# A change to a kernel

A Trainium2 kernel in raw Bass. Each change is traced through the code before it is run; then its result is given, and at the end why.

## The inputs

From the reference program:

~~~python
D_MODEL = 1024
BATCH = 1
SEQ = 256
DEPTH = 2
M_HEADS = 4
M_HEAD_DIM = 128
M_WIDTH = M_HEADS * M_HEAD_DIM
M_CONV = 4
M_CHUNK = 128
M_INIT = -1e30
ROPE_DIM = 64
ROPE_THETA = 10000.0
S_HEADS = 8
S_HEAD_DIM = ROPE_DIM
S_WIDTH = S_HEADS * S_HEAD_DIM
S_KV_RANK = 256
IDX_HEADS = 4
IDX_DIM = ROPE_DIM
IDX_TOPK_MAX = 256
S_QBLOCK = 64
DA_HEADS = 4
DA_HEAD_DIM = ROPE_DIM
DA_V_DIM = 2 * DA_HEAD_DIM
DA_WIDTH = DA_HEADS * DA_V_DIM
DA_QBLOCK = 128
N_BRANCH = 3
BRANCH_WIDTH = 512
FF_DIM = ((8 * D_MODEL + 3 * 256 - 1) // (3 * 256)) * 256
EPS = 1e-6
_SEG_SIZES = (
    2 * M_WIDTH,
    M_WIDTH,
    M_WIDTH,
    2 * M_HEADS,
    S_WIDTH,
    S_KV_RANK,
    IDX_HEADS * IDX_DIM,
    IDX_DIM,
    IDX_HEADS,
    2 * DA_HEADS * DA_HEAD_DIM,
    2 * DA_HEADS * DA_HEAD_DIM,
    DA_WIDTH,
    N_BRANCH * D_MODEL,
)
IN_COLS = sum(_SEG_SIZES)
RET_HEADS = 4
RET_QK_DIM = D_MODEL // RET_HEADS
RET_V_DIM = 2 * RET_QK_DIM
RET_V_TOTAL = RET_HEADS * RET_V_DIM
def setup_inputs(seed=0):
    out = dict(first_inputs(seed))
    for name, value in second_inputs(seed + 1).items():
        if name != "x":
            out[name + "_2"] = value
    return out
def setup_inputs(seed=0):
    import zlib
    import numpy as np
    out = dict(_drawn_inputs(seed))
    spreads = {}
    factors = {'b_gate': 2.691,
     'dsa_kv_norm_g': 3.349,
     'dsa_q_norm_g': 3.19,
     'dsa_k_norm_g': 8.0,
     'norm_ffn0_2': 3.4,
     'norm_final_2': 22.844,
     'norm_mix0_2': 4.488,
     'norm_mix1_2': 8.0,
     'norm_ffn1_2': 64.0}
    for name, (base, spread) in spreads.items():
        noise = np.random.default_rng([zlib.crc32(name.encode()), seed]).standard_normal(out[name].shape)
        drawn = base * np.exp(spread * noise) if base else spread * noise
        out[name] = __import__('jax').numpy.asarray(drawn.astype(out[name].dtype))
    for name, factor in factors.items():
        out[name] = (out[name] * factor).astype(out[name].dtype)
    return out
~~~

## The kernel

This version passes the check below. Parts that the changes do not touch are left out, as marked.

~~~python
import math
from contextlib import ExitStack
import numpy as np
import concourse.bass as bass
from concourse import mybir
F32 = mybir.dt.float32
F32R = mybir.dt.float32r
I32 = mybir.dt.int32
ALU = mybir.AluOpType
ACT = mybir.ActivationFunctionType
AX = mybir.AxisListType
P = 128
D = 1024
KT = D // P
SEQ = 256
TT = SEQ // P
DEPTH = 2
HALF = 512
# ... lines 19 to 27 left out
C_QK, C_V, C_O, C_IF = 0, 1024, 1536, 2048
C_SQ, C_CKV, C_IQ, C_IK, C_IW, C_DQ, C_DK, C_DV, C_G = 2056, 2568, 2824, 3080, 3144, 3148, 3660, 4172, 4684
IN_COLS = 7756
# ... lines 31 to 34 left out
UNIT = 2048
RING = 6
SPLITS = 4
HALVES = 4
LAYER_HALVES = DEPTH * KT
LAYER_COLUMNS = 16
# ... lines 41 to 46 left out
ZW = IN_COLS - C_O
# ... lines 48 to 63 left out
        self.name, self.sem = name, sem
        self.marked, self.seen = 0, {}
    def tick(self, n=1):
        self.marked += n
        return n
# ... lines 69 to 80 left out
def build(nc, a, out):
    ctx = ExitStack()
    with ctx:
        def sb(name, shape, dt=F32):
            return ctx.enter_context(nc.sbuf_tensor(name, shape, dt))
# ... lines 86 to 95 left out
        with ExitStack() as room:
            ring_low = room.enter_context(nc.sbuf_tensor("ring_low", [P, RING, UNIT], F32R))
        ring = sb("ring", [P, RING, UNIT])
# ... lines 99 to 101 left out
        with ExitStack() as room:
            ybuf_tmp_high = room.enter_context(nc.sbuf_tensor("ybuf_tmp_high", [P, 3 * 4 * SEQ + 4 * HALF], F32R))
# ... lines 104 to 113 left out
        hsum = sb("hsum", [P, 4, 80])
        kA, kB, kY = 0, 50, 66
# ... lines 116 to 137 left out
        with ExitStack() as mixers:
            def mx(name, shape):
                return mixers.enter_context(nc.sbuf_tensor(name, shape, F32))
# ... lines 141 to 153 left out
        with ExitStack() as ffns:
            def fx(name, shape, dt=F32R):
                return ffns.enter_context(nc.sbuf_tensor(name, shape, dt))
            parts = fx("parts", [P, 2, KT + 4, SEQ])
            split = fx("split", [P, SPLITS, 2, UNIT])
        late_halves = [oT_high[:, KT:2 * KT, :].rearrange("p k t -> p (k t)"), ybuf_tmp_high[:, 0:UNIT],
                       ybuf_tmp_high[:, 3 * 4 * SEQ:3 * 4 * SEQ + UNIT],
# ... lines 161 to 164 left out
        def overlay(name, skip, shape, dt=F32):
            with ExitStack() as room:
                if skip:
                    room.enter_context(nc.sbuf_tensor(name + "_skip", [P, skip // 4], F32))
                return room.enter_context(nc.sbuf_tensor(name, shape, dt))
        K = 1024
        xparts = overlay("xparts", 0, [P, 2, KT, SEQ], F32R)
        merged_parts = [overlay("merged_high", 4 * K, [P, KT, SEQ], F32R), overlay("merged_low", 16 * K, [P, KT, SEQ], F32R)]
        halves = overlay("halves", 24 * K, [P, HALVES, 2, UNIT // 2], F32R)
        rw = overlay("ret_weights", 16 * K, [P, RH, 384])
        rg = overlay("ret_gate", 56 * K, [P, RH, TT, HALF])
        oT_low = overlay("oT_low", 56 * K, [P, 2 * KT, SEQ], F32R)
        rv = overlay("ret_v", 72 * K, [P, TT, 4 * HALF])
        yparts = overlay("yparts", 56 * K, [P, 2, KT, SEQ], F32R)
        cC = overlay("conv_c", 72 * K, [P, KT, SEQ])
        cu = overlay("conv_u", 80 * K, [P, KT, SEQ])
        at_tile = 4 * ZW
# ... lines 182 to 194 stand in the diff
        def zc(tt, col, n):
            return zt[:, tt, col - C_O:col - C_O + n]
        ident = const[:, K_ID:K_ID + P]
# ... lines 198 to 207 left out
        loaded = [signal(f"weights_loaded{i}") for i in range(RING)]
# ... lines 209 to 224 left out
        column_high = signal("column_unit_high")
        column_low = signal("column_unit_low")
# ... lines 227 to 267 left out
        unit_of_column, column_read, column_free = [], [], []
        def unit_k(w, col, n, kh):
            return w[kh * HALF:(kh + 1) * HALF, col:col + n].rearrange("(k p) c -> p k c", p=P)
        def unit_r(w, r):
            return w[r * 256:(r + 1) * 256, :].rearrange("(k p) c -> p k c", p=P)
        def place(n, shape):
            k, c = shape
            return ring[:, n % RING, 0:k * c].rearrange("p (k c) -> p k c", k=k)
        def place_split(m, shape):
            k, c = shape
            return [split[:, split_place(m), i, 0:k * c].rearrange("p (k c) -> p k c", k=k) for i in range(2)]
        def half_of(n, j, by_column):
            if by_column:
                return place(n, (KT, 256))[:, :, j * P:(j + 1) * P]
            return ring[:, n % RING, j * (UNIT // 2):(j + 1) * (UNIT // 2)]
        def half_place(h):
            return (h if h < LAYER_HALVES + RET_HALVES else h + 2) % HALVES
        def place_half(h, by_column):
            if h < LAYER_HALVES:
                whole = [late_halves[h % HALVES][:, i * (UNIT // 2):(i + 1) * (UNIT // 2)] for i in range(2)]
# ... lines 288 to 298 stand in the diff
        z_v, z_o = (C_V, 512), (C_O, 512)
        z_if_sq, z_ckv, z_index, z_dq, z_dk, z_dv = [(C_IF + 440 * i, min(440, C_G - C_IF - 440 * i)) for i in range(6)]
        def score_bank(j):
            return (0, P, range(j, 8, 2)) if j < 2 else (1, SEQ, range(j // 4 * 4 + j % 2, j // 4 * 4 + 4, 2))
# ... lines 303 to 314 left out
        def _(eng):
# ... lines 316 to 325 left out
            place_free = {}
            def take(shape):
                n = issued[0]
                issued[0] += 1
                eng.wait_ge(loaded[n % RING].sem, 16 * (n // RING + 1))
                return place(n, shape)
            def take_split(shape):
                issued[0] += 1
                n_split[0] += 1
                unit_of_split.append(issued[0] - 1)
                unit_read.append((low_made, n_split[0]))
                eng.wait_ge(low_made.sem, n_split[0])
                return place_split(n_split[0] - 1, shape)
# ... lines 339 to 341 left out
            def take_half(j, by_column):
# ... lines 343 to 346 left out
                unit_of_half.append((issued[0] - 1, j, by_column))
                if len(half_free) <= h:
                    half_free.append(half_read[h - HALVES])
                if j == 1:
                    unit_read.append((half_low, h + 1))
                eng.wait_ge(half_low.sem, h + 1)
                return place_half(h, by_column)
# ... lines 354 to 367 stand in the diff
                half_read.append((sig or used, (sig or used).marked))
            def free_bank(b):
                for sig, token in last.pop(b, []):
                    eng.wait_ge(sig.sem, token)
            def fill(pool):
                i = turn.get(pool, 0)
# ... lines 374 to 377 left out
            def hand(ins, b, who):
                sig, banks = (for_act, act_banks) if who == "act" else (for_dve, dve_banks)
                ins.then_inc(sig.sem, sig.tick())
                banks.append(b)
# ... lines 382 to 385 left out
            def mm(o, l, r, first, final, **kw):
                return nc.tensor.matmul(o, l, r, start=first, stop=final, **kw)
            def point(name):
                points.setdefault(name, []).append(
                    {act_freed.name: for_act.marked, dve_freed.name: for_dve.marked})
            def read(ins, units):
                if ins is not None:
# ... lines 393 to 396 left out
            def columns_done(sig, units):
                read_by(sig, units)
                column_read.extend([(sig, sig.marked)] * units)
            def split_done(sig, units):
                split_read.extend([(sig, sig.marked)] * units)
            def mm3(o, l, r, first, final):
                mm(o, l(0), r(0), first, False)
                mm(o, l(0), r(1), False, False)
                return mm(o, l(1), r(0), False, final)
            def transposes(src_of, n_src, who, pool=ALL, rows=P):
# ... lines 407 to 513 left out
            def chunk_tiles(n, bias=None):
                views = [take((4, n)), take((4, n))]
                for tt in range(TT):
                    b = fill(ALL)
                    if bias is not None:
                        mm(bank[b][:, 0:n], bias_row[:, bias:bias + 1].broadcast_to([P, P]), bias_parts[:, 0:n], True, False)
                    for k in range(KT):
                        ins = mm(bank[b][:, 0:n], xn_tile(k, tt), views[k // 4][:, k % 4, :],
                                 k == 0 and bias is None, k == KT - 1)
# ... lines 523 to 526 left out
            def chunk(n):
                for _ in chunk_tiles(n):
# ... lines 529 to 533 left out
            def split_chunk(n, part, bias=None):
                b = [fill(ALL) for _ in range(TT)]
                for u in range(2):
                    if bias is not None and u == 0:
                        for tt in range(TT):
                            mm(bank[b[tt]][:, 0:n], bias_row[:, bias:bias + 1].broadcast_to([P, P]), bias_parts[:, 0:n],
                               True, False)
                    w = take_column((4, n))
                    ins = []
# ... lines 543 to 549 stand in the diff
                        columns_done(used, 1)
                    else:
                        hand(ins[3], b[0], "act")
                        hand(ins[7], b[1], "act")
                        columns_done(for_act, 1)
                    yield
            def split_feature_major(who):
                w = [take_column((4, 512)) for _ in range(2)]
                for fp in range(2):
                    b = fill(ALL)
# ... lines 560 to 566 stand in the diff
            def feature_major(who, tiles=4):
                views = [take((4, 512)), take((4, 512))]
                for fp in range(2):
                    b = fill(ALL)
                    for f in range(2):
                        for k in range(KT):
                            c = (2 * fp + f) * P
                            ins = mm(bank[b][:, f * SEQ:(f + 1) * SEQ], views[k // 4][:, k % 4, c:c + P],
# ... lines 575 to 577 left out
            def tiles(body, big):
                if big is None:
# ... lines 580 to 584 left out
            def gate_or_up(n, who, big=None, between=None):
                b = [fill(LOW), fill(LOW)]
                shape = (4, 512) if n == 512 else (8, 256)
                for first in range(0, KT, shape[0]):
                    w = take_split(shape)
                    def body(tt):
                        c = slice(tt * P, (tt + 1) * P)
                        ins = []
                        for k in range(first, first + shape[0]):
                            input_ready(k)
                            ins.append(mm3(bank[b[tt]][:, 0:n], lambda i: parts[:, i, k, c],
                                           lambda i: w[i][:, k - first, :], k == 0, k == KT - 1))
                        return ins
                    if between is not None and first == 0:
# ... lines 599 to 603 left out
                    if first + shape[0] < KT:
# ... lines 605 to 670 left out
            def layer(li):
# ... lines 672 to 690 left out
                def gates(branch):
                    for _ in gate_tiles(branch):
                        pass
# ... lines 694 to 756 left out
                def branch(br):
                    eng.wait_ge(act_freed.sem, pe.point("branch", act_freed))
                    views = [take((2, 1024)), take((2, 1024))]
# ... lines 760 to 783 left out
                for j in range(6):
                    tt, _, hs = score_bank(j)
# ... lines 786 to 994 left out
            def combine(big, ends=False):
# ... lines 996 to 1002 left out
                with eng.If(big):
                    for out in outs:
                        product(1, out, first=True, final=False)
                        product(0, out, first=False, final=True).then_inc(for_dve.sem, 1)
# ... lines 1007 to 1043 left out
        def _(eng):
# ... lines 1045 to 1047 left out
            def A(out, in_, func, **kw):
                return nc.scalar.activation(out, in_, func, **kw)
# ... lines 1050 to 1057 left out
            def roots(o, i):
                eng.wait_ge(mean_sq.sem, act.next(mean_sq))
                A(o, i, ACT.Sqrt).then_inc(root.sem, root.tick())
            def evac_features(gain, dst, pairs):
                for kp in pairs:
                    b = take()
                    for j in range(2):
                        k = 2 * kp + j
                        g = 1.0 if gain is None else gcol[:, gain + k:gain + k + 1]
                        ins = A(dst[:, k, :], b[:, j * SEQ:(j + 1) * SEQ], ACT.Copy, scale=g)
# ... lines 1068 to 1070 left out
            def square(order):
                for tt, h in order:
# ... lines 1073 to 1075 left out
                    unread = tmp[:, 2 * h + tt, :] if order is BY_HALF else xs[:, tt, c]
                    ins = A(unread, x[:, tt, c], ACT.Square, accum_out=xhalf[:, h, tt:tt + 1])
                points_x[0] = True
                ins.then_inc(squares.sem, squares.tick())
            def norm_root(order=BY_TILE):
                square(order)
                roots(xsum[:, 2, :], xsum[:, 1, :])
            def highs(gain, dst=parts, pairs=range(4)):
                for kp in pairs:
                    b = take()
                    for j in range(2):
                        k = 2 * kp + j
                        ins = A(dst[:, 0, k, :], b[:, j * SEQ:(j + 1) * SEQ], ACT.Copy,
# ... lines 1089 to 1091 left out
            def half_highs(count):
                for _ in range(count):
# ... lines 1094 to 1096 left out
                    eng.wait_ge(loaded[n % RING].sem, 16 * (n // RING + 1))
                    sig, value = half_free[h]
                    eng.wait_ge(sig.sem, value)
                    A(place_half(h, by_column)[0], half_of(n, j, by_column),
                      ACT.Copy).then_inc(half_high.sem, half_high.tick())
            nth_column = [0]
            def column_highs(count):
                for _ in range(count):
                    c = nth_column[0]
                    nth_column[0] += 1
                    n, size = unit_of_column[c]
# ... lines 1108 to 1115 stand in the diff
            def norm(gain, evacuate=None, order=BY_TILE):
                norm_root(order)
                eng.wait_ge(rstd_dve.sem, act.next(rstd_dve))
                A(xs[:, 1, :], x[:, 1, :], ACT.Copy, scale=xsum[:, 3, 1:2]).then_inc(xs_act.sem, xs_act.tick())
                if evacuate is None:
# ... lines 1121 to 1124 left out
            def expert_high(units, first=dense_splits):
                for _ in range(units):
                    n, m = unit_of_split[nth_split[0]], nth_split[0]
                    nth_split[0] += 1
                    eng.wait_ge(loaded[n % RING].sem, 16 * (n // RING + 1))
                    if m - SPLITS >= first:
                        sig, value = split_read[m - SPLITS]
                        eng.wait_ge(sig.sem, value)
                    A(split[:, split_place(m), 0, :], ring[:, n % RING, :],
                      ACT.Copy).then_inc(high_act.sem, high_act.tick())
            def gated(n, normed=True):
                for tt in (1, 0):
                    b = take()
                    ins = A(sg[:, tt, 0:n], b[:, 0:n], ACT.Silu, scale=1.0 if normed else xsum[:, 3, tt:tt + 1])
                    ins.then_inc(act_freed.sem, act_freed.tick())
            def hidden_high(n, late):
                for tt in (1, 0):
                    copy(hidden(0, late)[:, 0:n // P, tt * P:(tt + 1) * P],
                         view=lambda b: b[:, 0:n].rearrange("p (f t) -> p f t", t=P))
            def ffn_act(groups, gain, first):
                ups = [group_units(i, groups)[0] for i in range(len(groups))]
                downs = [n // 256 for _, n in groups]
                total = units_of(groups)
                def highs_to(count):
                    count = first + min(count, total)
                    expert_high(max(0, count - nth_split[0]), first)
# ... lines 1151 to 1154 left out
                roots(xsum[:, 2, :], xsum[:, 1, :])
# ... lines 1156 to 1165 left out
                assert nth_split[0] == first + total
            def experts_act():
                for e in range(NE):
# ... lines 1169 to 1181 left out
                    bs = [take() for _ in range(4)]
                    for i, b in enumerate(bs):
                        h = i % 2
                        A(ysb[:, 1 - i // 2, h * HALF:(h + 1) * HALF], b[:, :],
                          ACT.Copy).then_inc(act_freed.sem, act_freed.tick())
            def layer(li):
# ... lines 1188 to 1190 left out
                for i in range(2):
                    A(mix_high[i][:, :, :], xnT[:, 4 * i:4 * i + 4, :], ACT.Copy).then_inc(mix_high_made.sem, mix_high_made.tick())
                column_highs(2)
                for c in range(4):
                    copy(cpad[:, 2 * c:2 * c + 2, 3:SEQ + 3], view=lambda b: b[:, :].rearrange("p (f t) -> p f t", f=2))
                    if c in (1, 3):
                        column_highs(2)
                def z_evac(col, n, func=ACT.Copy):
# ... lines 1199 to 1208 stand in the diff
                def turned_heads(first):
                    for w in (first, first + 1):
                        for half in range(2):
                            copy(hT4[:, w, 2 * half:2 * half + 2, :].rearrange("p f t -> p (f t)"))
# ... lines 1213 to 1219 stand in the diff
                            h += 8 * tt
                            s = pbuf[:, j, i * ns:(i + 1) * ns]
                            ins = A(s, s, ACT.Exp, bias=nmax[:, h:h + 1], accum_out=psum_row[:, 0, h:h + 1])
                        ins.then_inc(prob_act.sem, prob_act.tick())
                z_evac(*z_ckv)
                column_highs(2)
                for f in range(KT):
                    eng.wait_ge(conv_dve.sem, act.next(conv_dve))
                    A(mqkT[:, f, :], mqkT[:, f, :], ACT.Silu).then_inc(silu_act.sem, silu_act.tick())
# ... lines 1229 to 1231 left out
                z_evac(*z_index)
                z_evac(*z_if_sq)
# ... lines 1234 to 1241 left out
                A(f, f, ACT.Exp, scale=-1.0).then_inc(act_step.sem, act_step.tick())
                eng.wait_ge(act_step.sem, act.latest(act_step))
                A(f, f, ACT.Ln, bias=1.0).then_inc(logf_act.sem, logf_act.tick())
                roots(hsum[:, 2, kB:kY], hsum[:, 1, kB:kY])
                for tt in range(TT):
                    copy(v_ext[:, tt, :, 0:M_DH], view=lambda b: b[:, :].rearrange("p (h d) -> p h d", h=4))
                z_evac(*z_o, ACT.Sigmoid)
                turned_heads(0)
                z_evac(*z_dq)
                exps()
                z_evac(*z_dk)
                head_roots(8, 24)
                z_evac(*z_dv)
                tile = iter([(0, 0), (1, 0), (0, 1), (1, 1)])
                def gate_tile():
                    tt, i = next(tile)
                    b = take()
                    A(zc(tt, C_G + (2 + i) * HALF, HALF), b[:, :], ACT.Sigmoid).then_inc(act_freed.sem, act_freed.tick())
# ... lines 1260 to 1265 left out
                A(floor[:, 1, :], floor[:, 0, :], ACT.Exp).then_inc(floor_act.sem, floor_act.tick())
                for h in range(M_HEADS):
                    eng.wait_ge(dve_freed.sem, act.point("exponents", dve_freed))
                    for s, c in enumerate((slice(0, SEQ), slice(SEQ, 384))):
                        ins = A(pbuf[:, h, c], pbuf[:, h, c], ACT.Exp, bias=floor[:, 4, 4 * s + h:4 * s + h + 1])
                    ins.then_inc(decay_act.sem, decay_act.tick())
# ... lines 1272 to 1283 stand in the diff
                        A(zc(tt, C_G + (4 + i) * HALF, HALF), b[:, :],
                          ACT.Sigmoid).then_inc(act_freed.sem, act_freed.tick())
                last_gates((0, 1), 0)
                for j in range(3):
# ... lines 1288 to 1290 left out
                roots(hsum[:, 2, kY:kY + 8], hsum[:, 1, kY:kY + 8])
                for half in range(2):
                    b = take()
                    ins = A(yT[:, 2, 2 * half:2 * half + 2, :].rearrange("p f t -> p (f t)"), b[:, :], ACT.Copy,
# ... lines 1295 to 1306 left out
            def setup():
                eng.wait_ge(params.sem, 16 * PARAMS)
                eng.wait_ge(setup_dve.sem, act.next(setup_dve))
                for r in (0, 32):
                    ins = A(bias_parts[r:r + 12, :], bstage[r:r + 12, :], ACT.Copy)
                ins.then_inc(bias_high.sem, bias_high.tick())
                eng.wait_ge(lam_dve.sem, act.next(lam_dve))
                A(lam[:, 1, :], lam[:, 0, :], ACT.Exp).then_inc(lam_act.sem, lam_act.tick())
# ... lines 1315 to 1326 left out
            def o_highs():
                for _ in range(2):
# ... lines 1329 to 1331 left out
                    A(oT_high[:, 2 * fp:2 * fp + 2, :].rearrange("p f t -> p (f t)"), b[:, :],
                      ACT.Copy).then_inc(act_freed.sem, act_freed.tick())
# ... lines 1334 to 1351 left out
            first = layer_splits * DEPTH
# ... lines 1353 to 1364 left out
            for c in range(4):
                half_highs(2)
                eng.wait_ge(dve_freed.sem, act.point("conv2 B", dve_freed))
                A(yparts[:, 0, 2 * c:2 * c + 2, :], cC[:, 2 * c:2 * c + 2, :],
                  ACT.Copy).then_inc(y_high.sem, y_high.tick())
# ... lines 1370 to 1380 left out
            A(rt2[:, 3, :], rt2[:, 2, :], ACT.Exp).then_inc(exp2_act.sem, exp2_act.tick())
# ... lines 1382 to 1386 left out
        def _(eng):
# ... lines 1388 to 1443 left out
            def weights_low(units):
                for _ in range(units):
# ... lines 1446 to 1448 left out
                    V.tensor_tensor(split[:, split_place(m), 1, :], ring[:, n % RING, :],
                                    split[:, split_place(m), 0, :].bitcast(F32),
                                    ALU.subtract).then_inc(low_made.sem, low_made.tick())
            nth_half = [0]
            def half_lows(count):
                for _ in range(count):
# ... lines 1455 to 1457 left out
                    high, low = place_half(h, by_column)
                    eng.wait_ge(half_high.sem, h + 1)
                    V.tensor_tensor(low, half_of(n, j, by_column), high.bitcast(F32),
                                    ALU.subtract).then_inc(half_low.sem, half_low.tick())
# ... lines 1462 to 1465 left out
            def turned_low(kp):
# ... lines 1467 to 1469 left out
                high, low = (merged_parts[i][:, 2 * kp:2 * kp + 2, :].rearrange("p f t -> p (f t)") for i in range(2))
                V.tensor_tensor(low, b[:, :], high.bitcast(F32), ALU.subtract).then_inc(x_low.sem, 1)
# ... lines 1472 to 1493 left out
            def hidden_lows(n, late):
                eng.wait_ge(act_freed.sem, dve.point("turned", act_freed))
                for tt in (1, 0):
                    b = bank[low_banks[nth_low[0]]]
                    nth_low[0] += 1
                    high, low = (hidden(i, late)[:, 0:n // P, tt * P:(tt + 1) * P] for i in range(2))
                    V.tensor_tensor(low, b[:, 0:n].rearrange("p (f t) -> p f t", t=P), high.bitcast(F32),
                                    ALU.subtract).then_inc(hidden_low.sem, 1)
# ... lines 1502 to 1557 left out
            def setup():
# ... lines 1559 to 1573 left out
                low = bias_parts[32:32 + DEPTH * 6, :]
                V.tensor_tensor(low, bstage[32:32 + DEPTH * 6, :], low.bitcast(F32),
                                ALU.subtract).then_inc(bias_made.sem, bias_made.tick())
                eng.wait_ge(lam_act.sem, dve.next(lam_act))
                for li in range(DEPTH):
                    lam_init = 0.8 - 0.6 * math.exp(-0.3 * li)
                    then(V.tensor_tensor(lam[:, 2, li:li + 1], lam[:, 1, 2 * li + 1:2 * li + 2], lam[:, 1, 2 * li:2 * li + 1],
                                         ALU.subtract))
                    then(V.tensor_scalar(lam[:, 3, li:li + 1], lam[:, 2, li:li + 1], lam_init, None, ALU.subtract))
# ... lines 1583 to 1593 left out
            def mlstm_scans():
# ... lines 1595 to 1597 left out
                then(V.scalar_tensor_tensor(f, f, 0.0, rowf[:, ROW_LOG, :], ALU.min, ALU.subtract))
                then(V.tensor_tensor_scan(total, one, f, 0.0, ALU.mult, ALU.add))
                then(V.tensor_tensor(key, i, total, ALU.subtract))
                then(V.tensor_tensor_scan(cm, one, key, NEG, ALU.mult, ALU.max))
                then(V.scalar_tensor_tensor(rowf[:, ROW_FLOOR, :], total, -1.0, cm, ALU.mult, ALU.subtract))
# ... lines 1603 to 1605 left out
            def column_lows(count):
                for _ in range(count):
                    c = nth_column[0]
# ... lines 1609 to 1617 stand in the diff
                    V.tensor_tensor(xs_low[:, 4 * i:4 * i + 4, :], xnT[:, 4 * i:4 * i + 4, :], mix_high[i][:, :, :].bitcast(F32),
                                    ALU.subtract)
            def convolve(li):
                for f in range(KT):
                    if f == 4:
                        column_lows(2)
                    if f == 6:
                        column_lows(2)
# ... lines 1626 to 1636 left out
            def out_norm():
                for tt in range(TT):
                    heads_sum(heads(yb[:, tt, :], 4), 4, P, hsum[:, 0, kY + 4 * tt:kY + 4 * tt + 4])
                mean_squares(hsum[:, 1, kY:kY + 8], hsum[:, 0, kY:kY + 8], P)
                then(inverse_root(hsum, slice(kY, kY + 8)))
                for tt in range(TT):
                    y = heads(yb[:, tt, :], 4)
                    ins = V.tensor_tensor(y, y, bc(hsum[:, 3, kY + 4 * tt:kY + 4 * tt + 4], P), ALU.mult)
# ... lines 1645 to 1659 left out
            def mlstm_values():
                eng.wait_ge(floor_act.sem, dve.next(floor_act))
                for h in range(M_HEADS):
# ... lines 1663 to 1669 left out
                    then(V.tensor_tensor(d, d, fl, ALU.max))
                    then(V.reciprocal(r, d))
                    for tt in range(TT):
# ... lines 1673 to 1678 stand in the diff
                    ins = V.tensor_tensor(yb[:, tt, :], yb[:, tt, :], zc(tt, C_O, HALF), ALU.mult)
                ins.then_inc(yb_dve.sem, yb_dve.tick())
            def top_keys():
                for tt in range(TT):
# ... lines 1683 to 1706 left out
                    then(V.tensor_scalar(m, m, 1.0, -NEG, ALU.subtract, ALU.mult))
# ... lines 1708 to 1721 left out
            def layer(li):
# ... lines 1723 to 1727 left out
                column_lows(2)
                convolve(li)
                def z_heads(r, lo, hi):
                    return hsum[:, r, kA:kB].rearrange("p (t c) -> p t c", t=TT)[:, :, lo:hi]
                def z_sums(cols):
                    for tt in range(TT):
                        o = kA + 25 * tt
                        for i, (col, nh, w) in cols:
                            heads_sum(heads(zc(tt, col, nh * w), nh), nh, w, hsum[:, 0, o + 8 * i:o + 8 * i + nh])
# ... lines 1737 to 1739 left out
                def rope_from_z(col, i):
                    for tt in range(TT):
                        c = kA + 25 * tt + 8 * i
                        rope(zc(tt, col, 512), 8, tt, hsum[:, 3, c:c + 8], qk_gain[:, (0, 2, 3)[i], li, :],
                             done=rope_dve if tt else None)
# ... lines 1745 to 1756 stand in the diff
                for k in range(2):
                    g = G_KV + 2 * li + k
                    ins = V.tensor_scalar(ckvT[:, k, :], b[:, k * SEQ:(k + 1) * SEQ], gcol[:, g:g + 1], None, ALU.mult)
# ... lines 1760 to 1775 left out
                for tt in range(TT):
                    heads_sum(heads(kv[:, tt, 0:HALF], 8), 8, HD, hsum[:, 0, kB + 8 * tt:kB + 8 * tt + 8])
                mean_squares(hsum[:, 1, kB:kY], hsum[:, 0, kB:kY], HD)
                then(inverse_root(hsum, slice(kB, kY)))
                for tt in range(TT):
                    rope(kv[:, tt, 0:HALF], 8, tt, hsum[:, 3, kB + 8 * tt:kB + 8 * tt + 8], qk_gain[:, 1, li, :],
# ... lines 1782 to 1800 left out
                def merge(br, first):
                    eng.wait_ge(act_freed.sem, dve.point("gates", act_freed))
                    for h in range(2):
                        for tt in range(TT):
# ... lines 1805 to 1808 left out
                            g = zc(tt, C_G + br * D + h * HALF, HALF)
                            m = xs[:, tt, h * HALF:(h + 1) * HALF]
                            if first:
# ... lines 1812 to 1819 left out
                                    ins.then_inc(mrg_dve.sem, mrg_dve.tick())
                mlstm_weights()
                eng.wait_ge(mix_high_made.sem, dve.next(mix_high_made))
# ... lines 1823 to 1831 stand in the diff
                then(V.reciprocal(psum_row[:, 1, :], psum_row[:, 0, :]))
                then(V.tensor_scalar(psum_row[:, 2, :], psum_row[:, 1, :], lam[:, 3, li:li + 1], None, ALU.mult))
                for n in range(8):
# ... lines 1835 to 1839 left out
                    t = tmp[:, n % 2, 0:ns]
                    then(V.tensor_scalar(t, pbuf[:, j + 1, cols], psum_row[:, 2, c + 1:c + 2], None, ALU.mult))
                    p = pbuf[:, j, cols]
# ... lines 1843 to 1850 stand in the diff
                eng.wait_ge(dve_freed.sem, dve.latest(dve_freed))
                out_norm().then_inc(yb_dve.sem, yb_dve.tick())
                merge(0, False)
# ... lines 1854 to 1876 left out
            for i in range(8):
# ... lines 1878 to 1888 left out
                V.tensor_tensor(o[:, f, :], u[0], u[1], ALU.subtract)
# ... lines 1890 to 1909 left out
            def o_lows(h):
                for fp in (2 * h, 2 * h + 1):
# ... lines 1912 to 1915 left out
                    V.tensor_tensor(oT_low[:, f, :].rearrange("p f t -> p (f t)"), b[:, :],
                                    oT_high[:, f, :].rearrange("p f t -> p (f t)").bitcast(F32),
                                    ALU.subtract).then_inc(x_low.sem, 1)
# ... lines 1919 to 1947 left out
            for c in range(4):
# ... lines 1949 to 1955 left out
                V.tensor_tensor(yparts[:, 1, pair, :], cC[:, pair, :], yparts[:, 0, pair, :].bitcast(F32),
                                ALU.subtract).then_inc(y_low.sem, y_low.tick())
# ... lines 1958 to 2016 left out
        def _(eng):
# ... lines 2018 to 2034 left out
            def stream(src, shape):
# ... lines 2036 to 2039 left out
                eng.dma_start(place(n, shape), src).then_inc(loaded[n % RING].sem, 16)
# ... lines 2041 to 2050 left out
            def ffn_stream(groups, wg, wu, wd):
                def part(w, c, width):
                    if width == 512:
                        columns(w, c)
                    else:
                        stream(w[:, c:c + width].rearrange("(k p) c -> p k c", p=P), (8, width))
                for i in range(len(groups) + 1):
                    if i < len(groups):
                        c, width = groups[i]
                        part(wg, c, width)
                        part(wu, c, width)
                    if i:
                        c, width = groups[i - 1]
                        rows_of(wd, width // 256, c // 256)
            for li in range(DEPTH):
                w_in = a["w_in"][li]
                def gates(branch):
                    for i in range(2):
                        columns(w_in, C_G + (2 * branch + i) * HALF)
                def branch(br):
# ... lines 2071 to 2106 left out
def tables():
# ... lines 2108 to 2114 left out
    for tt in range(TT):
# ... lines 2116 to 2121 left out
    row, col = np.arange(P)[:, None], np.arange(P)[None, :]
# ... lines 2123 to 2160 left out
~~~

## The check

Each version is built for the chip and then run in the instruction-level simulator with its race detector on. The run must end, and the outputs must be finite and agree with the reference within bounds. A version can fail by a data race, a semaphore race, a deadlock, NaN or inf, wrong values, a read of memory that it has not written, or a refusal by the build. The simulator fills memory that was never written with NaN and refuses most reads of bytes that still belong to an earlier tile.

## Change 1, to the kernel above

~~~diff
--- before.py
+++ after.py
@@ -182,13 +182,24 @@
         at_gates = 4 * (C_G - C_O)
         at_heads = 4 * (ZF + TT * M_HEADS * (M_DH + 1))
         at_pbuf = at_heads + 4 * (CP + KT * SEQ)
-        columns_high = [overlay("columns_high0", at_gates, [P, UNIT], F32R),
-                        overlay("columns_high1", at_tile + at_gates, [P, UNIT], F32R),
-                        overlay("columns_high2", at_pbuf + 4 * 3 * HALF, [P, UNIT], F32R), ybuf_tmp_high[:, 0:UNIT]]
+        z_high = overlay("z_high", 0, [P, TT, ZW], F32R)
         mix_high = [overlay(f"mix_high{i}", i * at_tile + at_gates + 4 * UNIT, [P, KT // 2, SEQ], F32R) for i in range(TT)]
-        gates_high = [overlay("gates_high0", 4 * (C_IF - C_O), [P, UNIT], F32R),
-                      overlay("gates_high1", at_tile + 4 * (C_IF - C_O), [P, UNIT], F32R),
-                      overlay("gates_high2", at_heads + 4 * UNIT, [P, UNIT], F32R)]
+        def in_tile(tt, col):
+            return z_high[:, tt, col - C_O:col - C_O + UNIT], {(tt, col, 0), (tt, col, 1)}
+        def in_tiles(col):
+            c = col - C_O
+            return z_high[:, :, c:c + UNIT // 2], {(tt, at, i) for tt in range(TT) for at, i in
+                                                   {C_G: ((C_G, 0),), C_IF: ((C_IF, 0),)}.get(col, ((col, 0),))}
+        def outside(name, at, view=None):
+            return (overlay(name, at, [P, UNIT], F32R)[:, :] if view is None else view), {name}
+        probs_room = outside("columns_high2", at_pbuf + 4 * 3 * HALF)
+        rows_room = outside("rows", 0, ybuf_tmp_high[:, 0:UNIT])
+        heads_room = outside("gates_high2", at_heads + 4 * UNIT)
+        first, second = [in_tile(tt, C_G) for tt in range(TT)]
+        dead, also_dead = [in_tile(tt, C_IF) for tt in range(TT)]
+        both_dead, branch0, branch2 = in_tiles(C_IF), in_tiles(C_G), in_tiles(C_G + 2 * D)
+        homes = [first, second, probs_room, rows_room, first, second, probs_room, rows_room,
+                 dead, also_dead, branch2, dead, branch2, also_dead, heads_room, dead]
         gate_in_high = overlay("gate_in_high", at_heads, [P, KT, SEQ], F32R)
         bank = [ctx.enter_context(nc.psum_tensor(f"bank{i}", [P, HALF], F32)) for i in range(8)]
         zt = z[:, :].rearrange("p (t c) -> p t c", t=TT)
@@ -288,11 +299,19 @@
             else:
                 whole = [halves[:, half_place(h), i, :] for i in range(2)]
             return [w.rearrange("p (k c) -> p k c", k=KT) for w in whole] if by_column else whole
-        def column_place(c):
-            i = c % LAYER_COLUMNS
-            if i < 8:
-                return columns_high[i % 4]
-            return gates_high[2 if i == 14 else 0 if i == 15 else i % 2]
+        def column_place(c, size=UNIT):
+            n = unit_of_column[c][0] % RING
+            high = homes[c % LAYER_COLUMNS][0]
+            flat = len(high.shape) == 2
+            views = [ring[:, n, 0:size], ring_low[:, n, 0:size]]
+            if flat:
+                return high[:, 0:size], *views
+            return high, *[v.rearrange("p (t c) -> p t c", t=TT) for v in views]
+        def column_tiles(c, width):
+            high, _, low = column_place(c)
+            if len(high.shape) == 2:
+                return [lambda k, v=v: v[:, k * width:(k + 1) * width] for v in (high, low)]
+            return [lambda k, v=v: v[:, k // 2, k % 2 * width:(k % 2 + 1) * width] for v in (high, low)]
         def group_units(i, groups):
             up = (2 if groups[i][1] == HALF else 1) if i < len(groups) else 0
             return up, groups[i - 1][1] // 256 if i else 0
@@ -354,14 +373,13 @@
             def take_column(shape):
                 n, c = issued[0], len(unit_of_column)
                 issued[0] += 1
-                i = c % LAYER_COLUMNS
-                before = {14: [], 15: [c - 3]}.get(i, [c - 4] if 4 <= i < 8 else [c - 2] if i > 9 else [])
-                column_free.append([column_read[j] for j in before] + place_free.pop(i, []))
                 k, width = shape
                 unit_of_column.append((n, k * width))
+                i = c % LAYER_COLUMNS
+                before = [j for j in range(i) if homes[j][1] & homes[i][1]][-2:]
+                column_free.append([column_read[c - i + j] for j in before] + place_free.pop(i, []))
                 eng.wait_ge(column_low.sem, c + 1)
-                whole = (column_place(c)[:, 0:k * width], ring_low[:, n % RING, 0:k * width])
-                return [v.rearrange("p (k c) -> p k c", k=k) for v in whole]
+                return column_tiles(c, width)
             def half_done(ins=None, sig=None):
                 if ins is not None:
                     ins.then_inc(used.sem, used.tick())
@@ -543,7 +561,7 @@
                     for tt in range(TT):
                         c = slice(tt * P, (tt + 1) * P)
                         for k in range(4 * u, 4 * u + 4):
-                            ins.append(mm3(bank[b[tt]][:, 0:n], lambda i: part(i, k)[:, c], lambda i: w[i][:, k % 4, :],
+                            ins.append(mm3(bank[b[tt]][:, 0:n], lambda i: part(i, k)[:, c], lambda i: w[i](k % 4),
                                            k == 0 and bias is None, k == KT - 1))
                     if u == 0:
                         ins[-1].then_inc(used.sem, used.tick())
@@ -560,7 +578,7 @@
                     for f in range(2):
                         for k in range(KT):
                             c = (2 * fp + f) * P
-                            ins = mm3(bank[b][:, f * SEQ:(f + 1) * SEQ], lambda i: w[k // 4][i][:, k % 4, c:c + P],
+                            ins = mm3(bank[b][:, f * SEQ:(f + 1) * SEQ], lambda i: w[k // 4][i](k % 4)[:, c:c + P],
                                       lambda i: mix_part(i, k), k == 0, k == KT - 1)
                     hand(ins, b, who)
                 columns_done(for_act, 2)
@@ -1108,8 +1126,8 @@
                     eng.wait_ge(loaded[n % RING].sem, 16 * (n // RING + 1))
                     for sig, value in column_free[c]:
                         eng.wait_ge(sig.sem, value)
-                    A(column_place(c)[:, 0:size], ring[:, n % RING, 0:size],
-                      ACT.Copy).then_inc(column_high.sem, column_high.tick())
+                    high, whole, _ = column_place(c, size)
+                    A(high, whole, ACT.Copy).then_inc(column_high.sem, column_high.tick())
             def input_highs(gain):
                 half_highs(2)
                 highs(gain, xparts)
@@ -1199,10 +1217,6 @@
                     for tt in range(TT):
                         b = take()
                         A(zc(tt, col, n), b[:, 0:n], func).then_inc(act_freed.sem, act_freed.tick())
-                def gates(branch):
-                    for i in range(2):
-                        column_highs(2)
-                        z_evac(C_G + (2 * branch + i) * HALF, HALF, ACT.Sigmoid)
                 def head_roots(lo, hi):
                     o, i = (hsum[:, r, kA:kB].rearrange("p (t c) -> p t c", t=TT)[:, :, lo:hi] for r in (2, 1))
                     roots(o, i)
@@ -1213,7 +1227,7 @@
                 def exps(highs_at=None):
                     for j in range(6):
                         if j == highs_at:
-                            column_highs(1)
+                            column_highs(2)
                         tt, ns, hs = score_bank(j)
                         eng.wait_ge(score_dve.sem, act.next(score_dve))
                         for i, h in enumerate(hs):
@@ -1272,12 +1286,13 @@
                 evac_features(None, yT[:, 1, :, :], (0, 1))
                 A(gate_in_high[:, :, :], xnT[:, :, :], ACT.Copy).then_inc(mix_high_made.sem, mix_high_made.tick())
                 turned_heads(2)
+                column_highs(4)
+                z_evac(C_G, HALF, ACT.Sigmoid)
+                roots(hsum[:, 2, kY:kY + 8], hsum[:, 1, kY:kY + 8])
                 column_highs(2)
-                roots(hsum[:, 2, kY:kY + 8], hsum[:, 1, kY:kY + 8])
-                gates(0)
+                z_evac(C_G + HALF, HALF, ACT.Sigmoid)
                 evac_features(G_MN + 4 * li, yT[:, 0, :, :], (0, 1))
-                exps(highs_at=3)
-                column_highs(1)
+                exps(highs_at=1)
                 def last_gates(tts, i):
                     for tt in tts:
                         b = take()
@@ -1609,9 +1624,8 @@
                     nth_column[0] += 1
                     n, size = unit_of_column[c]
                     eng.wait_ge(column_high.sem, c + 1)
-                    V.tensor_tensor(ring_low[:, n % RING, 0:size], ring[:, n % RING, 0:size],
-                                    column_place(c)[:, 0:size].bitcast(F32),
-                                    ALU.subtract).then_inc(column_low.sem, column_low.tick())
+                    high, whole, low = column_place(c, size)
+                    V.tensor_tensor(low, whole, high.bitcast(F32), ALU.subtract).then_inc(column_low.sem, column_low.tick())
             def mix_lows():
                 for i in range(2):
                     eng.wait_ge(mix_high_made.sem, dve.next(mix_high_made))
@@ -1673,6 +1687,7 @@
                         ins = V.tensor_scalar(yb[:, tt, h * P:(h + 1) * P], nd[:, tt, 0:128], r[:, tt:tt + 1], None,
                                               ALU.mult)
                     emptied(ins)
+                column_lows(1)
                 then(out_norm())
                 eng.wait_ge(act_freed.sem, dve.point("o", act_freed))
                 for tt in range(TT):
@@ -1745,12 +1760,12 @@
                 eng.wait_ge(act_freed.sem, dve.point("ckv", act_freed))
                 z_sums(((3, (C_CKV, 1, 256)),))
                 mean_squares(z_heads(1, 24, 25), z_heads(0, 24, 25), KV_RANK)
+                column_lows(2)
                 z_inverse(24, 25)
                 for tt in range(TT):
                     c = kA + 25 * tt + 24
                     ins = V.tensor_scalar(yb[:, tt, 0:256], zc(tt, C_CKV, 256), hsum[:, 3, c:c + 1], None, ALU.mult)
                 ins.then_inc(kvn_dve.sem, kvn_dve.tick())
-                column_lows(2)
                 if li == 0:
                     setup()
                 b = take()
@@ -1823,9 +1838,9 @@
                 V.tensor_tensor(xnT_low, xnT[:, :, :], gate_in_high[:, :, :].bitcast(F32), ALU.subtract)
                 column_lows(1)
                 merge(1, True)
-                column_lows(1)
+                column_lows(2)
                 mlstm_values()
-                column_lows(3)
+                column_lows(2)
                 scores(lambda tt: const[:, K_DIAG:K_DIAG + P] if tt == 0 else causal2)
                 column_lows(2)
                 eng.wait_ge(prob_act.sem, 12 * li + 12)
@@ -1843,8 +1858,6 @@
                     ins = V.scalar_tensor_tensor(p, p, psum_row[:, 1, c:c + 1], t, ALU.mult, ALU.add)
                     if n in (3, 5, 7):
                         ins.then_inc(diff_dve.sem, diff_dve.tick())
-                    if n == 3:
-                        column_lows(1)
                 for tt in range(TT):
                     b = take()
                     V.tensor_copy(yb[:, tt, :], b[:, :]).then_inc(dve_freed.sem, dve_freed.tick())
~~~

### Trace

1. Hunks in order.
- Layout: `columns_high`/`gates_high` become `z_high` and a list `homes` of 16 places.
- `column_place` returns high, whole and low views; `column_tiles` is new.
- `take_column`: `before` now comes from shared keys in `homes`.
- `split_chunk`, `split_feature_major`: `w[i](k)` replaces slicing.
- ACT `column_highs`: three views.
- ACT: `gates` removed.
- `exps`: 2 highs instead of 1.
- ACT layer: highs 4, C_G gate, `roots`, highs 2, second gate, `exps(highs_at=1)`.
- DVE `column_lows`: new views.
- `mlstm_values` gains `column_lows(1)`.
- The ckv `column_lows(2)` moves ahead of `z_inverse`.
- The later lows become 1, 2, 2, 2, and the one at `n == 3` goes.

2. Counts per layer. ACT highs: 2+2+2 by `c == 3`, 2 after `z_ckv`, then 4+2+2 = 16. DVE lows: 2, 2 at f=4, 2 at f=6, 2 in ckv, then 1+2+1+2+2 = 16. Both equal `LAYER_COLUMNS`, so every `column_low >= c+1` can be met by count.

3. Do the new views fit? `in_tiles(C_G + 2*D)` starts at 4684+2048-1536 = 5196 and ends at 6220 = ZW. Exact fit. `in_tile(tt, C_G)` covers 3148..5196, which is the old `columns_high0/1`; `in_tile(tt, C_IF)` covers 512..2560, the old `gates_high0/1`. `z_high` spans 49760 bytes from offset 0, the base that the old overlays used.

4. Do shapes agree for the two-tile home? High is [128, 2, 1024]; `v.rearrange("p (t c) -> p t c", t=TT)` on 2048 columns gives the same. Units 10 and 12 are gate units of 4 by 512, so `size` is 2048. Tile k=3 reads `v[:, 1, 512:1024]`, which is flat 1536..2048 of the ring. Flat units of width 440 read `k*440` out of 1760 copied columns, the last ending at 1760. Both match what was written. Each engine operand keeps partition dim 0 and at most two free dims in SBUF.

5. Is the low write sound? `ring_low` is entered in a closed room and `ring` is allocated next, so the two appear to share bytes. The subtract then writes exactly over its own input, with the same view order, element by element. That stays true for the three-dimensional view. High is read from another place.

6. Build order in `take_column`: `unit_of_column.append` precedes `column_tiles(c, width)`, which reads `unit_of_column[c]`. `column_read[c - i + j]` needs j already read at emission. Unit 3 has no earlier sharer, unit 5 needs 1, 11 needs 8, 12 needs 10, 13 needs 9, 15 needs 8 and 11. In `split_chunk`, `columns_done` runs after each u. All entries exist.

7. WAR within homes: units 4 to 7 wait for 0 to 3, as before. Units 8 and 9 keep `place_free` under the same indices and bytes; the lines that set it are left out. Unit 14 keeps its place and index. Unit 15 now follows 11 in `dead`, and its wait includes `column_read[11]`.

8. Unit 10 is new in `branch2`, with no earlier sharer. Who owns those bytes? `mix_high` lies at `i * at_tile + at_gates + 4 * UNIT`, element 5196 of each tile, 1024 elements: the same bytes. Does ACT write unit 10 while PE may still read `mix_high`? `split_feature_major` uses `mix_part`; gate input has its own `gate_in_high`. The calls that consume units 4 to 7 are left out, but ACT runs `z_evac` for ckv, index, if_sq, o, dq, dk and dv before `column_highs(4)`, each `take()` following a PE `hand`. The tensor page of the Trainium skill states that matmuls complete in program order, so such a bank wait covers every earlier read. DVE's `mix_lows` read feeds those matmuls and is ordered by the same chain.

9. Do `last_gates` overwrite a live unit? They write `C_G + (4 + i) * HALF`, elements 5196 and up, which are units 10 and 12. Unit 10 belongs to the second branch-0 chunk, evacuated earlier. Unit 12 is u=0 of the first last chunk; `hand(ins[3], b[0], "act")` occurs in u=1, after all eight tiles of unit 12. Bank 0's wait therefore implies unit 12 is finished in both token tiles. Closed by that hand.

10. Can the new order deadlock? ACT highs 8, 9, 10, then 11, which waits for PE on unit 8. PE needs `column_low` 9, given by DVE's `column_lows(1)`, which needs only high 9 and precedes `merge(1, True)`. Then DVE makes lows 9 and 10, needing high 11, already issued on ACT without waiting for unit 8. Chunk 8-9 can then end, and `z_evac(C_G)` with it.

11. `roots` now follows `z_evac(C_G)`, and DVE blocks in `out_norm` until it. Does chunk 8-9 need anything after `out_norm`? Its lows are made before `mlstm_values`. Its banks may need `emptied`, but each `emptied` comes before the added `column_lows(1)`. That added low needs `column_high` 12, that is unit 11, which waits for unit 8 only. No loop there. Could its banks wait for the scores? In the passing code low 12 preceded `scores` and needed high 12, issued after `z_evac(C_G)`; so that chunk already finished before the scores, and PE order is unchanged.

12. Next trip: highs 12 and 13 wait for PE on 10 and 9. Low 10 exists already, low 11 is in `mlstm_values`; PE could not have had chunk 10-11 before the mLSTM matmuls, since low 10 formerly came after them. DVE lows 12 and 13 need high 14, issued before the second `z_evac`. Then `scores` runs, and ACT passes j=0.

13. At j=1 highs 14 and 15 wait for `place_free` of 14, reads of 8 and 11, and their loads. Chunk 10-11 was already evacuated, so 8 and 11 are read. Ring loads are six units back; if two `branch` units lie between 11 and 15, unit 15 replaces 11. The full stream order is left out. DVE lows 14 and 15 need `column_high` 16 and precede the `prob_act` wait, which `exps` then satisfies.

14. The ckv move: lows 6 and 7 wait for highs issued right after `z_ckv`, which need units 2 and 3 read and lie before the silu waits. Nothing there needs `z_inverse`.

15. Removing `gates` on ACT leaves only its own call, `gates(0)`, replaced in line. The two evacuations keep the bank order: C_G, C_G+HALF, then `evac_features`.

16. Weighing: no fault followed. The riskiest access is unit 10 written over `mix_high`, closed by the bank waits in the `z_evac` calls; next is the wait chain round `roots`, closed by lows 9 and 10 before `mlstm_values`. What remains open is the hidden `place_free` and stream order. The forecast is a pass.

Verdict before the run: it passes the check (chance of passing: 82 in 100).

### Result

The version passed the check.

## Why change 1 passed

A near version failed with a data race:

~~~text
RaceCondition: Single-core race (core 0)
WRITE(z) without proper synchronization with prior op READ(z_high) which is PE instruction #749, but this WRITE is only synchronized with PE instructions through #746.
Prior Instruction I-959 :  PE Matmult out=[dt.float32@bank7_set:[[512, 128], [1, 512]]] in=[dt.float32r@z_high_set+5196:[[12440, 128], [1, 512]], dt.float32r@oT_high_set+3200:[[4096, 128], [1, 128]]] start_tensor_calc=False stop_tensor_calc=False tile_size=(128, 128) tile_position=(0, 0) 
[cut]
~~~

From that version to this one:

~~~diff
--- before.py
+++ after.py
@@ -200,5 +200,5 @@
         both_dead, branch0, branch2 = in_tiles(C_IF), in_tiles(C_G), in_tiles(C_G + 2 * D)
         homes = [first, second, probs_room, rows_room, first, second, probs_room, rows_room,
-                 dead, also_dead, branch2, dead, also_dead, branch2, heads_room, dead]
+                 dead, also_dead, branch2, dead, branch2, also_dead, heads_room, dead]
         gate_in_high = overlay("gate_in_high", at_heads, [P, KT, SEQ], F32R)
         bank = [ctx.enter_context(nc.psum_tensor(f"bank{i}", [P, HALF], F32)) for i in range(8)]
~~~

The easiest break is `last_gates` writing `zc(tt, C_G + (4 + i) * HALF, HALF)`: elements 5196 to 5708 for i=0, inside `branch2` (5196 to 6220 of both tiles). A chunk's second unit is still being read when its first bank is handed over: `hand(ins[3], b[0], "act")` fires after the tt=0 group, while the tt=1 group goes on reading the weights.

The near list put unit 13, the u=1 unit of the first last-gate chunk, in `branch2`. Its message fits: a WRITE of `z` was ordered with PE only through #746, while #749 still read `z_high_set+5196`, 512 wide. That is the high slice for `k % 4` = 0 in tile 0. Likely #746 is the handed matmul, and #749 is the third of the next `mm3`, which reads `r(0)` again. The message prints only "WRITE(z)", so the writing line is likely, not named.

The passing list swaps two homes. Unit 12, read at u=0, has `branch2`; all eight of its `mm3` calls precede `ins[3]` of u=1, so the same hand covers them. Unit 13 goes to `also_dead`, elements 512 to 2560 of tile 1, which these gate writes do not reach. The deciding rule comes from the code and the message: a handed bank releases only matmuls up to that point.

The trace in hindsight. Step 9 decided it: it placed unit 12 in u=0 and closed the overwrite by `hand(ins[3], b[0], "act")`, exactly what the near run confirms. Step 16 ranked `mix_high` as riskiest instead; the race shown is the one step 9 closed.

Step 11 is false in "which waits for unit 8 only": `column_highs` also waits on `loaded[n % RING].sem`, and `column_free` may hold `place_free` entries whose setting is not printed. Its conclusion stands.

The counts recompute: 16 highs, 16 lows, 6220 for ZW, 49760 bytes.

Step 7 (`place_free`), step 8 (consumers of units 4 to 7) and step 13 (stream order) rested partly on left-out lines, and step 5 on an apparent shared address. The pass settles these for the simulator; a chip run is not run.

To carry over. When weight units are placed over bytes that a chunk's own evacuation overwrites after waiting for the first bank's hand alone, check which unit the matmuls after that hand still read; only a unit finished before that hand may live there.
